# A change to a kernel

A Trainium2 kernel in Tile. Each change is traced through the code before it is run; then its result is given, and at the end why.

## The inputs

From the reference program:

~~~python
D_MODEL = 1024
BATCH = 1
SEQ = 1024
DEPTH = 2
DEC_BATCH = 8
DEC_SEQ = 1
PAST_LEN = 8192
PAGE_SIZE = 128
N_EVEN = (DEPTH + 1) // 2
N_ODD = DEPTH // 2
GLA_HEADS = 4
GLA_DK = D_MODEL // 2 // GLA_HEADS
GLA_DV = D_MODEL // GLA_HEADS
GLA_QK_WIDTH = GLA_HEADS * GLA_DK
GLA_V_WIDTH = GLA_HEADS * GLA_DV
GATE_RANK = 16
GATE_TEMP = 16.0
GLA_CHUNK = 64
SCONV_WIDTH = D_MODEL
SCONV_K = 3
CCONV_WIDTH = D_MODEL
CCONV_K = 31
RMS_EPS = 1e-6
LN_EPS = 1e-5
EVEN_SPLITS = (GLA_QK_WIDTH, GLA_QK_WIDTH, GLA_V_WIDTH, GLA_V_WIDTH, GATE_RANK,
               SCONV_WIDTH, SCONV_WIDTH, SCONV_WIDTH, SCONV_WIDTH)
EVEN_PROJ = sum(EVEN_SPLITS)
EVEN_MIX_WIDTH = GLA_V_WIDTH + SCONV_WIDTH
kernel_name = 'hybrid_gla_shortconv_conformer_decode_step'
_first_inputs = setup_inputs
_narrow_inputs = setup_inputs
~~~

The reference program's inputs, by name, type and shape:

~~~text
x_prompt: float32 [1, 1024, 1024]
x_sample: float32 [8, 1, 1024]
state_gla: float32 [1, 8, 4, 128, 256]
state_sconv: float32 [1, 8, 2, 1024]
state_cconv: float32 [1, 8, 30, 1024]
norm_g: float32 [2, 1024]
w_in_a: float32 [1, 1024, 7184]
w_gate_up: float32 [1, 16, 512]
b_gate_up: float32 [1, 512]
gla_norm_g: float32 [1, 256]
w_sconv: float32 [1, 3, 1024]
w_out_a: float32 [1, 2048, 1024]
w_in_c: float32 [1, 1024, 3072]
b_in_c: float32 [1, 3072]
w_dwconv: float32 [1, 31, 1024]
b_dwconv: float32 [1, 1024]
ln_g: float32 [1, 1024]
ln_b: float32 [1, 1024]
w_out_c: float32 [1, 1024, 1024]
b_out_c: float32 [1, 1024]
final_norm_g: float32 [1024]
~~~

## The kernel

This version passes the check below. Parts that the changes do not touch are left out, as marked.

~~~python
from contextlib import ExitStack
import concourse.bass as bass
import concourse.tile as tile
from concourse import mybir
from concourse._compat import with_exitstack
F32 = mybir.dt.float32
F32R = mybir.dt.float32r
I32 = mybir.dt.int32
AF = mybir.ActivationFunctionType
ALU = mybir.AluOpType
PSUM = bass.MemoryType.PSUM
DRAM = bass.MemoryType.DRAM
P = 128
NP = 1024
ND = 8
NT = NP + ND
CH = [(0, 384), (384, 384), (768, 264)]
KT = 8
H = 4
DV = 256
RANK = 16
RS = 80
VW = DV + RANK
PAD = 30
QS = 128.0 ** -0.5
EPS = 1e-6
LEPS = 1e-5
PAR = {}
_o = 0
for _n, _w in (("g0", 8), ("g1", 8), ("bgu", 4), ("gn", 2), ("wsc", 24), ("bic", 24), ("wdw", 248), ("bdw", 8),
               ("lng", 8), ("lnb", 8), ("boc", 8), ("fg", 8), ("eps", 4)):
    PAR[_n] = _o
    _o += _w
NPAR = _o
CONV = "dp dd pd pp dd dd pp dd".split()
HALVES = ()
DVE_PACE, POOL_PACE = (3.0, 2.69), (3.66, 2.89)
LNEXP, LOG, SILU, SIGMOID = "natural_log_exp_and_others", "natural_log", "silu_and_others", "sigmoid_and_others"
MU_ADD, VAR_ADD = (2,), (0, 1, 2)
FINAL_AT = (1, 0, 1)
HEAD_AT = (6, 3, 1)
OSQ_WAIT, STATE_AT = 4, 1
CENTER_POOL = ((1, 7), (0, 4, 5, 6), (3, 4, 6, 7))
SQ_POOL = ((0, 6), (1, 2, 5, 6, 7), (0, 1, 4, 5))
RMS_AT, RMS_WAIT, GATES_AT = 3, 7, 4
V_ACT = 2
W_AT = (3, 4)
STAGE_AT, BUILD_AT = 4, 10
STRASSEN = range(3, 15)
RING_STAGED, OWN_STAGED = 11, 16
ORDER = "hxw"
GATE_DVE = ((1, 4, 5, 7), (2,), (2, 6))
@with_exitstack
def hybrid_step(ctx, tc, xT, wv, wa, wup, woa, wic, woc, par, ident_d, mask_d, smask_d, sgla, ssc, scc,
                y_o, glap_o, scp_o, ccp_o, glas_o, scs_o, ccs_o):
    nc = tc.nc
    pe, act, dve, pool, sp = nc.tensor, nc.scalar, nc.vector, nc.gpsimd, nc.sync
    ctx.enter_context(tc.manual_schedule(engines={mybir.EngineType.Activation}))
    const = ctx.enter_context(tc.tile_pool(name="const", bufs=1))
    abig = ctx.enter_context(tc.tile_pool(name="abig", bufs=1))
    wp = ctx.enter_context(tc.tile_pool(name="wp", bufs=3))
    ring = ctx.enter_context(tc.tile_pool(name="ring", bufs=25))
    mmp = ctx.enter_context(tc.tile_pool(name="mmp", bufs=4, space=PSUM))
    gp = ctx.enter_context(tc.tile_pool(name="gp", bufs=4, space=PSUM))
    dram = ctx.enter_context(tc.tile_pool(name="dram", bufs=1, space=DRAM))
    cnt = [0]
    def nm(s):
        cnt[0] += 1
        return f"{s}{cnt[0]}"
    def T(shape, dt=F32, s="t"):
        return ring.tile(shape, dt, tag="t", name=nm(s))
    def mm_t():
        return mmp.tile([P, 512], F32, tag="mm", name=nm("mm"))
    def g_t():
        return gp.tile([P, 512], F32, tag="g", name=nm("g"))
    loaded = [None]
    def tables(name):
        if loaded[0] != name:
            act.preload_act_table_set(name)
            loaded[0] = name
    prm = const.tile([P, NPAR], F32, tag="prm", name="prm")
    ident = const.tile([P, P], F32, tag="ident", name="ident")
    mask = const.tile([P, P], I32, tag="mask", name="mask")
    wup_r = const.tile([P, 512], F32R, tag="misc", name="wup_r")[0:RS, :]
    ones_r = const.tile([P, P], F32R, tag="ones", name="ones")
    ones = ones_r.bitcast(F32)
    scp_t = const.tile([P, KT, 2], F32, tag="scp", name="scp_t")
    def pcol(n, i):
        return prm[:, PAR[n] + i:PAR[n] + i + 1]
    o_d = dram.tile([KT, P, NT], F32, tag="o_d", name="o_d")
    y_d = dram.tile([KT, P, NT], F32, tag="y_d", name="y_d")
    x1_d = dram.tile([KT, P, NT], F32, tag="x1_d", name="x1_d")
    dec_d = dram.tile([H, 3, ND, P], F32, tag="dec_d", name="dec_d")
    wh_d = dram.tile([4 * KT, P, KT * P], F32, tag="wh_d", name="wh_d")
    wl_d = dram.tile([4 * KT, P, KT * P], F32, tag="wl_d", name="wl_d")
    jobs = []
    def tick():
        for job in list(jobs):
            if job[1] > 0:
                job[1] -= 1
                continue
            try:
                job[1] = next(job[0]) or 0
            except StopIteration:
                jobs.remove(job)
    def start(gen, wait=0):
        jobs.append([gen, wait])
    def finish():
        while jobs:
            tick()
    def flat(src):
        return src.rearrange("p k c -> p (k c)")
    plan = []
    def plan_w(key, src, e, where=wp):
        plan.append((key, flat(src), src.shape[1] * src.shape[2], e, where))
    def plan_v(h, where=wp):
        for j in range(2):
            plan_w(("v", h, j), wv[h][:, j * 4:(j + 1) * 4, :], pool if h else dve, where)
    def plan_a(i):
        plan_w(("a", i), wa[i], pool)
    plan_v(0)
    plan_v(1, ring)
# ... lines 123 to 129 left out
    def blocks_of(q):
        return [(32, 16), (24, 40)][q % 2][0] + q // 2, [(32, 16), (24, 40)][q % 2][1] + q // 2
    for q in range(2 * KT):
        m0, m1 = blocks_of(q)
        if q in STRASSEN:
            for part, src in (("w0", flat(wa[m0])), ("s0", flat(wa[m1])), ("s1", None), ("w1", None)):
                plan.append(((part, q), src, KT * P, pool, wp))
        else:
            plan_a(m0)
            plan_a(m1)
    staged = [wic[j + i] for i in range(KT) for j in (8, 0)] + [wic[16 + i] for i in range(KT)] + list(
        woc[f] for f in range(KT))
    owned = list(range(RING_STAGED, RING_STAGED + OWN_STAGED))
    for f in range(KT):
        for j in (0, 1):
            plan_w(("o", f, j), woa[f, j], pool)
            if owned:
                plan.append((("stage", owned[0]), flat(staged[owned.pop(0)]), KT * P, pool, wp))
    keys = [("c", j + i) for i in range(KT) for j in (8, 0)] + [("c", 16 + i) for i in range(KT)] + [
        ("f", f) for f in range(KT)]
    for i, key in enumerate(keys):
        if i < RING_STAGED + OWN_STAGED:
            plan.append((key, i, KT * P, None, None))
        else:
            plan_w(key, staged[i], pool)
    raws, parts, used, sums_of = [], [], [0], {}
    def stage_weights():
        for i, src in enumerate(staged[:RING_STAGED]):
            r, h, l = T([P, KT * P], s="pw"), T([P, KT * P], F32R, s="ph"), T([P, KT * P], F32R, s="pl")
            sp.dma_start(out=r, in_=flat(src))
            yield 0
            act.activation(h, r, AF.Copy)
            pool.tensor_tensor(out=l, in0=r, in1=h.bitcast(F32), op=ALU.subtract)
            sp.dma_start(out=wh_d[i], in_=h.bitcast(F32))
            sp.dma_start(out=wl_d[i], in_=l.bitcast(F32))
            yield 0
    def load_ahead(i):
        while len(raws) < min(i, len(plan)):
            _, src, n, e, _ = plan[len(raws)]
            if e is None or src is None:
                raws.append(None)
                continue
            raw = wp.tile([P, 1088], F32, tag="raw", name=nm("wr"), bufs=2)
            sp.dma_start(out=raw[:, :n], in_=src)
            raws.append(raw)
    def split_ahead(i):
        while len(parts) < min(i, len(plan)):
            load_ahead(len(parts) + 2)
            key, src, n, e, where = plan[len(parts)]
            raw = raws[len(parts)]
            if key[0] == "s0":
                pair_sums(key[1])
            if key[0] in ("s0", "s1"):
                raw = sums_of[key[1]][key[0] == "s1"]
            elif key[0] == "w1":
                raw = raws[len(parts) - 2]
            if e is None:
                h = wp.tile([P, 1088], F32R, tag="wh", name=nm("wh"))
                l = wp.tile([P, 1088], F32R, tag="wl", name=nm("wl"))
                sp.dma_start(out=h[:, :n].bitcast(F32), in_=wh_d[src])
                sp.dma_start(out=l[:, :n].bitcast(F32), in_=wl_d[src])
                parts.append((h, l))
                continue
            if where is ring:
                h, l = T([P, n], F32R, s="wh"), T([P, n], F32R, s="wl")
            else:
                h = wp.tile([P, 1088], F32R, tag="wh", name=nm("wh"))
                l = wp.tile([P, 1088], F32R, tag="wl", name=nm("wl"))
            act.activation(h[:, :n], raw[:, :n], AF.Copy)
            e.tensor_tensor(out=l[:, :n], in0=raw[:, :n], in1=h[:, :n].bitcast(F32), op=ALU.subtract)
            parts.append((h, l))
            if key[0] == "stage":
                sp.dma_start(out=wh_d[key[1]], in_=h[:, :n].bitcast(F32))
                sp.dma_start(out=wl_d[key[1]], in_=l[:, :n].bitcast(F32))
    def pair_sums(q):
        if q not in sums_of:
            e0 = next(i for i, p in enumerate(plan) if p[0] == ("w0", q))
            load_ahead(e0 + 2)
            a, b = raws[e0], raws[e0 + 1]
            s0, s1 = T([P, KT * P], s="s0"), T([P, KT * P], s="s1")
            lo, hi = slice(0, 512), slice(512, 1024)
            dve.tensor_tensor(out=s0[:, lo], in0=b[:, lo], in1=b[:, hi], op=ALU.add)
            dve.tensor_tensor(out=s0[:, hi], in0=s0[:, lo], in1=a[:, lo], op=ALU.subtract)
            dve.tensor_tensor(out=s1[:, lo], in0=a[:, lo], in1=b[:, lo], op=ALU.subtract)
            dve.tensor_tensor(out=s1[:, hi], in0=a[:, hi], in1=s0[:, hi], op=ALU.subtract)
            sums_of[q] = s0, s1
    def W(*key, ahead=2):
        while plan[used[0]][0][0] == "stage":
            used[0] += 1
        i = used[0]
        assert plan[i][0] == key, (plan[i][0], key)
        used[0] += 1
        split_ahead(i + 1 + ahead)
        return parts[i]
    def new_a(s):
        return [abig.tile([P, 2 * KT, n], F32R, tag=f"A{c}", name=nm(s)) for c, (_, n) in enumerate(CH)]
    def unit(c, terms, mid=None, into=None, part=(True, True)):
        out = mm_t()[:, :CH[c][1]] if into is None else into
        seq = [(t, p) for p in ORDER for t in terms] if ORDER[0] != "k" else [(t, p) for t in terms for p in ORDER[1:]]
        for i, ((wh, wl, xh, xl), p) in enumerate(seq):
            pe.matmul(out, wl if p == "w" else wh, xl if p == "x" else xh, start=(into is None and i == 0),
                      stop=(part[1] and i == len(seq) - 1))
            if mid and i == mid[0]:
                mid[1]()
        return out
    def a_terms(w, a, c):
        h, l = w
        return [(h[:, k * P:(k + 1) * P], l[:, k * P:(k + 1) * P], a[c][:, k, :], a[c][:, KT + k, :])
                for k in range(KT)]
    def units(w, a):
        for c in range(3):
            yield c, slice(CH[c][0], CH[c][0] + CH[c][1]), unit(c, a_terms(w, a, c))
            tick()
    xk = [T([P, NT], s="x") for _ in range(KT)]
    xf = [T([P, 4, P], s="xf") for _ in range(2)]
    A = new_a("A")
    def split_x(c, k, src, lo, hi):
        act.activation(A[c][:, k, lo:hi], src, AF.Copy, scale=pcol("g0", k))
        dve.scalar_tensor_tensor(out=A[c][:, KT + k, lo:hi], in0=src, scalar=pcol("g0", k),
                                 in1=A[c][:, k, lo:hi].bitcast(F32), op0=ALU.mult, op1=ALU.subtract)
    def load_x(k, lo, hi):
        sp.dma_start(out=xk[k][:, lo:hi], in_=xT[:, k, lo:hi])
    load_ahead(1)
    sp.dma_start(out=prm, in_=par)
    for j in range(2):
        load_ahead(j + 1)
        sp.dma_start(out=xf[j], in_=xT[:, j * 4:j * 4 + 4, 0:P])
    parts_of = [(0, P, CH[0][1]), (1, 0, CH[1][1]), (2, 0, CH[2][1])]
    for c, lo, hi in parts_of:
# ... lines 259 to 266 left out
    def split_rest():
        for c, lo, hi in parts_of:
            for k in range(KT):
                split_x(c, k, xk[k][:, CH[c][0] + lo:CH[c][0] + hi], lo, hi)
                if c and k % 4 == 3:
                    yield
    sp.dma_start(out=ident, in_=ident_d)
    sp.dma_start(out=mask, in_=mask_d)
    smask = T([P, NT], s="smask")
    sp.dma_start(out=smask, in_=smask_d)
# ... lines 277 to 283 left out
    def v_proj(h):
        w, width = [W("v", h, j, ahead=2 - j if h else 1 - j) for j in range(2)], VW if h == 0 else DV
        V = [T([P, 4, DV], s="V") for _ in range(2)]
# ... lines 287 to 314 left out
    def v_dec(h, vd):
        ps = g_t()
        vT[h] = const.tile([P, 2, ND], F32, tag="vT", name=nm("vT"), bufs=3)
        for hf in range(2):
            pe.transpose(ps[:, hf * ND:(hf + 1) * ND], vd[:, hf * P:(hf + 1) * P], ident[:ND, :ND])
        act.activation(vT[h].rearrange("p a t -> p (a t)"), ps[:, 0:2 * ND], AF.Copy)
        yield
    def rstd_chain(ps, out, inv_n, eps_i):
        tables(LNEXP)
        act.activation(out, ps, AF.Ln, bias=pcol("eps", eps_i), scale=inv_n)
        act.activation(ps, ps, AF.Identity, bias=pcol("eps", 2 + eps_i), scale=-0.5 * inv_n)
        act.activation(out, out, AF.Exp, scale=-0.5)
        dve.tensor_tensor(out=ps, in0=ps, in1=out, op=ALU.mult)
        dve.tensor_tensor(out=ps, in0=ps, in1=out, op=ALU.mult)
        dve.scalar_tensor_tensor(out=out, in0=ps, scalar=1.5, in1=out, op0=ALU.add, op1=ALU.mult)
    def colsum(terms, c):
        lo, n = CH[c]
        ps = g_t()
        for i, t in enumerate(terms):
            pe.matmul(ps[:, :n], ones, t, start=(i == 0), stop=(i == len(terms) - 1))
        return ps[:, :n]
    def in_parts(t):
        h, l = T([P, NT], F32R, s="sh"), T([P, NT], F32R, s="sl")
        act.activation(h, t, AF.Copy)
        pool.tensor_tensor(out=l, in0=t, in1=h.bitcast(F32), op=ALU.subtract)
        return h, l
    def colsum_parts(hl, c):
        lo, n = CH[c]
        ps = g_t()
        for i, t in enumerate(hl):
            pe.matmul(ps[:, :n], ones_r, t[:, lo:lo + n], start=(i == 0), stop=(i == 1))
        return ps[:, :n]
# ... lines 347 to 365 left out
        for c, (lo, n) in enumerate(CH):
# ... lines 367 to 385 left out
    G = {}
    def gates(h):
        la = T([P, NT], s="la")
        tm = T([P, NT], s="tm")
        for lo, n in CH:
# ... lines 391 to 396 left out
        act.activation(tm, tm, AF.Exp, scale=-1.0)
# ... lines 398 to 404 left out
        act.activation(E1, b, AF.Exp, scale=1.0 / 16)
# ... lines 406 to 411 left out
        act.activation(E2, b, AF.Exp, scale=-1.0 / 16)
        act.activation(E3, E3, AF.Exp, scale=1.0 / 16)
        sm = const.tile([P, 32], F32, tag="sm", name=nm("sm"), bufs=2)
# ... lines 415 to 424 left out
    def kq_proj(h):
        qe, ke, kd, sm = G[h]
        for c, s, ps in units(W("a", 4 + h), A):
            dve.tensor_tensor(out=ke[:, s], in0=ps, in1=ke[:, s], op=ALU.mult)
            dve.tensor_tensor(out=kd[:, s], in0=ps, in1=kd[:, s], op=ALU.mult)
        for c, s, ps in units(W("a", h), A):
            dve.scalar_tensor_tensor(out=qe[:, s], in0=ps, scalar=QS, in1=qe[:, s], op0=ALU.mult, op1=ALU.mult)
    SG = {}
    def gla(h, V):
        qe, ke, kd, sm = G[h]
        dq = const.tile([P, 3, ND], F32, tag="dq", name=nm("dq"), bufs=2)
# ... lines 436 to 460 left out
        ps = g_t()
# ... lines 462 to 464 left out
        sp.dma_start(out=dec_d[h].rearrange("j b d -> (j b) d"), in_=dqT)
# ... lines 466 to 471 left out
        s0 = [T([P, ND, P], s="s0") for _ in range(2)]
        for hf in range(2):
            sp.dma_start(out=s0[hf], in_=sgla[h, hf])
        yield
        S = [T([P, 4, DV], s="S") for _ in range(2)]
# ... lines 477 to 491 left out
        sp.dma_start(out=glap_o[h], in_=sv(7))
        o = [T([P, NT], s="o") for _ in range(2)]
        for Q in range(2):
            for hf in range(2):
                ps = g_t()
                hs = slice(hf * P, (hf + 1) * P)
                for j in range(4):
                    p_ = Q * 4 + j
                    lo = Q * 512 + j * P
                    pe.matmul(ps[:, j * P:(j + 1) * P], V[Q][:, j, hs], scT[:, Q, j * P:(j + 1) * P],
                              start=True, stop=(p_ == 0))
                    if p_ > 0:
                        pe.matmul(ps[:, j * P:(j + 1) * P], sv(p_ - 1)[:, hs], qe[:, lo:lo + P], start=False, stop=True)
                act.activation(o[hf][:, Q * 512:(Q + 1) * 512], ps, AF.Copy)
            yield
        for hf in range(2):
            pool.tensor_tensor(out=s0[hf], in0=s0[hf], in1=abc, op=ALU.mult)
            for b in range(ND):
                dve.scalar_tensor_tensor(out=s0[hf][:, b, :], in0=kbc[:, b, :], scalar=vT[h][:, hf, b:b + 1],
                                         in1=s0[hf][:, b, :], op0=ALU.mult, op1=ALU.add)
            sp.dma_start(out=glas_o[h, hf], in_=s0[hf])
        yield
        pr = kbc
        for hf in range(2):
            pool.tensor_tensor(out=pr, in0=s0[hf], in1=qbc, op=ALU.mult)
            dve.tensor_reduce(out=o[hf][:, NP:], in_=pr, axis=mybir.AxisListType.X, op=ALU.add)
        sq = T([P, NT], s="osq")
        rso = T([P, NT], s="rso")
# ... lines 520 to 522 left out
        hl = in_parts(sq)
        yield OSQ_WAIT
        for c, (lo, n) in enumerate(CH):
            rstd_chain(colsum_parts(hl, c), rso[:, lo:lo + n], 1.0 / DV, 0)
        for hf in range(2):
            dve.scalar_tensor_tensor(out=o[hf], in0=o[hf], scalar=pcol("gn", hf), in1=rso, op0=ALU.mult, op1=ALU.mult)
            dve.tensor_tensor(out=o[hf], in0=o[hf], in1=SG[h, hf], op=ALU.mult)
            sp.dma_start(out=o_d[2 * h + hf], in_=o[hf])
    def g_proj(h):
        for hf in range(2):
            sg = T([P, NT], s="sg")
            for c, s, ps in units(W("a", 8 + 2 * h + hf), A):
                dve.tensor_tensor(out=sg[:, s], in0=ps, in1=rs[:, s], op=ALU.mult)
            tables(SILU)
            act.activation(sg, sg, AF.Silu)
            SG[h, hf] = sg
    start(split_rest())
    tick()
    start(input_rms(), RMS_AT)
    Vs = [v_proj(0)]
    start(gates(0), GATES_AT)
    Vs.append(v_proj(1))
    for h in range(H):
        kq_proj(h)
# ... lines 547 to 550 left out
        if h + 2 < H:
            Vs.append(v_proj(h + 2))
    sscs = const.tile([P, KT, 2, ND], F32, tag="ident", name="sscs")
    scs_t = const.tile([P, KT, 2, ND], F32, tag="mask", name="scs_t")
    sp.dma_start(out=sscs, in_=ssc)
    cupd = const.tile([P, 2, KT, ND], F32, tag="al", name="cupd")
    cu_t, pd = cupd[:, 0], cupd[:, 1]
    late = const.tile([P, 512], F32, tag="misc", name="late")
    cf = late[:, 0:KT * 32].rearrange("p (k r j) -> p k r j", k=KT, r=2)
    ccp_t = late[:, KT * 32:KT * (32 + PAD)].rearrange("p (k j) -> p k j", k=KT)
    def conv_state():
        for j in range(2):
            st = T([P, 4, PAD, ND], s="cst")
            pr = T([P, 4, PAD, ND], s="cpr")
            sp.dma_start(out=st, in_=scc[:, j * 4:j * 4 + 4])
            sp.dma_start(out=ccs_o[:, j * 4:j * 4 + 4, 0:PAD - 1, :], in_=st[:, :, 1:PAD, :])
            yield 1
            for i in range(4):
                w = prm[:, PAR["wdw"] + (j * 4 + i) * 31:PAR["wdw"] + (j * 4 + i) * 31 + PAD]
                pool.tensor_tensor(out=pr[:, i], in0=st[:, i], in1=w.unsqueeze(2).to_broadcast([P, PAD, ND]), op=ALU.mult)
                dve.tensor_reduce(out=pd[:, j * 4 + i, :], in_=pr[:, i].rearrange("p j b -> p b j"),
                                  axis=mybir.AxisListType.X, op=ALU.add)
                yield
        bdw = prm[:, PAR["bdw"]:PAR["bdw"] + KT]
        dve.tensor_tensor(out=pd, in0=pd, in1=bdw.unsqueeze(2).to_broadcast([P, KT, ND]), op=ALU.add)
        wd = prm[:, PAR["wdw"]:PAR["wdw"] + KT * 31].rearrange("p (k j) -> p k j", j=31)
        ev, od = wd[:, :, 0:31:2], wd[:, :, 1:30:2]
        dve.tensor_tensor(out=cf[:, :, 0, 0:15], in0=od, in1=ev[:, :, 0:15], op=ALU.subtract)
        dve.tensor_scalar(out=cf[:, :, 0, 15:16], in0=ev[:, :, 15:16], scalar1=-1.0, scalar2=None, op0=ALU.mult)
        dve.tensor_tensor(out=cf[:, :, 1, 1:16], in0=od, in1=ev[:, :, 1:16], op=ALU.subtract)
        dve.tensor_scalar(out=cf[:, :, 1, 0:1], in0=ev[:, :, 0:1], scalar1=-1.0, scalar2=None, op0=ALU.mult)
    TQ, T1 = {}, {}
    def build_t():
        n = CH[0][1]
        for k in range(4):
            a, b = T([P, 2 * n], s="xa"), T([P, 2 * n], s="xb")
            for t, kk in ((a, k), (b, k + 4)):
                sp.dma_start(out=t, in_=xT[:, kk, 0:2 * n])
                act.activation(t, t, AF.Copy, scale=pcol("g0", kk))
            ts = [T([P, 2, n], F32R, s="tq") for _ in range(3)]
            tf = T([P, 2 * n], s="tf")
            f = [tf[:, :n], tf[:, n:], b[:, :n]]
            yield
            dve.tensor_tensor(out=f[1], in0=b[:, n:], in1=a[:, n:], op=ALU.subtract)
            dve.tensor_tensor(out=a[:, n:], in0=a[:, n:], in1=a[:, :n], op=ALU.subtract)
            dve.tensor_tensor(out=f[0], in0=b[:, n:], in1=a[:, n:], op=ALU.subtract)
            dve.tensor_tensor(out=f[2], in0=b[:, :n], in1=f[0], op=ALU.subtract)
            for j in range(3):
                act.activation(ts[j][:, 0, :], f[j], AF.Copy)
                pool.tensor_tensor(out=ts[j][:, 1, :], in0=f[j], in1=ts[j][:, 0, :].bitcast(F32), op=ALU.subtract)
            for j in range(3):
                TQ[j + 2, k] = ts[j]
            T1[k] = a[:, n:]
            yield
    built = build_t()
    start(built, BUILD_AT)
    def first_pair():
        while any(job[0] is built for job in jobs):
            tick()
        for k in range(4):
            act.activation(A[1][:, k, :], T1[k], AF.Copy)
            dve.tensor_tensor(out=A[1][:, KT + k, :], in0=T1[k], in1=A[1][:, k, :].bitcast(F32), op=ALU.subtract)
    def put_back():
        lo, n = CH[1]
        for k in range(4):
            if k % 2 == 0:
                x = T([P, 2, n], s="xp")
                sp.dma_start(out=x, in_=xT[:, k:k + 2, lo:lo + n])
            split_x(1, k, x[:, k % 2], 0, n)
    def x_quarter(c, k0):
        return [(A[c][:, k0 + k, :], A[c][:, KT + k0 + k, :]) for k in range(4)]
    def product(w, half, xs):
        h, l = w
        out = mm_t()[:, :CH[0][1]]
        for i, (p, k) in enumerate((p, k) for p in ORDER for k in range(4)):
            ws = slice((half * 4 + k) * P, (half * 4 + k + 1) * P)
            pe.matmul(out, (l if p == "w" else h)[:, ws], xs[k][p == "x"], start=(i == 0), stop=(i == 11))
        tick()
        return out
    def add(out, ps, t):
        dve.tensor_tensor(out=out, in0=ps, in1=t, op=ALU.add)
    def pair_products(q, take, d0, d1, done):
        n = CH[0][1]
        e0 = used[0]
        w0 = W("w0", q)
        s0, s1 = W("s0", q, ahead=1), W("s1", q, ahead=0)
        if q == STRASSEN[0]:
            first_pair()
        u = T([P, 2, n], s="u2")
        r00, r01 = d0[0][:, d0[1]:d0[1] + n], d0[0][:, d0[1] + n:d0[1] + 2 * n]
        r10, r11 = d1[0][:, d1[1]:d1[1] + n], d1[0][:, d1[1] + n:d1[1] + 2 * n]
        tq = lambda j: [(TQ[j, k][:, 0, :], TQ[j, k][:, 1, :]) for k in range(4)]
        act.activation(u[:, 0], product(w0, 0, x_quarter(0, 0)), AF.Copy)
        take(0, 2, unit(2, a_terms(w0, A, 2)))
        add(r00, product(w0, 1, x_quarter(0, 4)), u[:, 0])
        w1 = W("w1", q, ahead=0)
        add(u[:, 1], product(s0, 1, tq(2)), u[:, 0])
        p5 = product(s0, 0, x_quarter(1, 0))
        add(r01, p5, u[:, 1])
        split_ahead(e0 + 5)
        add(r10, product(s1, 0, tq(3)), u[:, 1])
        add(r11, p5, r10)
        take(1, 2, unit(2, a_terms(w1, A, 2)))
        add(r10, product(w1, 1, tq(4)), r10)
        done(1, slice(0, 2 * n))
        if q + 1 in STRASSEN:
            pair_sums(q + 1)
        add(r01, product(s1, 1, x_quarter(1, 4)), r01)
        done(0, slice(0, 2 * n))
    def pair_units(q, take, *_):
        for m, j in enumerate(blocks_of(q)):
            i = used[0]
            left = next((k for k, p in enumerate(plan[i + 1:]) if p[0][0] == "w0"), 9)
            for c, s, ps in units(W("a", j, ahead=min(2, left)), A):
                take(m, c, ps)
    Bm = []
    def gated_parts(k, src=None):
        if src is None:
            src = T([P, NT], s="yl")
            sp.dma_start(out=src, in_=y_d[k])
        bh = T([P, NT], F32R, s="bh")
        bl = T([P, NT], F32R, s="bl")
        act.activation(bh, src, AF.Copy)
        (pool, dve)[k % 2].tensor_tensor(out=bl, in0=src, in1=bh.bitcast(F32), op=ALU.subtract)
        Bm.append((bh, bl))
    def all_parts():
        for k in range(KT - 1):
            gated_parts(k)
            yield
    for i in range(KT):
        cs = T([P, NT], s="cs")
        ch = T([P, 2 + NT], s="ch")
        pool.memset(ch[:, 0:2], 0.0)
        cuts = [slice(lo, lo + n) for lo, n in CH]
        def take_ch(m, c, ps):
            s = cuts[c]
            if m:
                dve.tensor_tensor(out=ch[:, s.start + 2:s.stop + 2], in0=ps, in1=cs[:, s], op=ALU.mult)
            else:
                dve.tensor_tensor(out=cs[:, s], in0=ps, in1=rs2[:, s], op=ALU.mult)
        def done_ch(m, s):
            if m == 0:
                dve.tensor_tensor(out=cs[:, s], in0=cs[:, s], in1=rs2[:, s], op=ALU.mult)
                d = ch[:, s.start + 2:s.stop + 2]
                dve.tensor_tensor(out=d, in0=d, in1=cs[:, s], op=ALU.mult)
        def take_gz(m, c, ps):
            s = cuts[c]
            dve.tensor_tensor(out=(gt, zs)[m][:, s], in0=ps, in1=rs[:, s], op=ALU.mult)
        def done_gz(m, s):
            t = (gt, zs)[m]
            dve.tensor_tensor(out=t[:, s], in0=t[:, s], in1=rs[:, s], op=ALU.mult)
        q = 2 * i
        (pair_products if q in STRASSEN else pair_units)(q, take_ch, (cs, 0), (ch, 2), done_ch)
        w3 = [pcol("wsc", i * 3 + j) for j in range(3)]
        y = cs
        act.activation(y[:, :NP], ch[:, 0:NP], AF.Copy, scale=w3[0])
        for j in (1, 2):
            dve.scalar_tensor_tensor(out=y[:, :NP], in0=ch[:, j:j + NP], scalar=w3[j], in1=y[:, :NP],
                                     op0=ALU.mult, op1=ALU.add)
        act.activation(y[:, NP:], sscs[:, i, 0, :], AF.Copy, scale=w3[0])
        dve.scalar_tensor_tensor(out=y[:, NP:], in0=sscs[:, i, 1, :], scalar=w3[1], in1=y[:, NP:],
                                 op0=ALU.mult, op1=ALU.add)
        dve.scalar_tensor_tensor(out=y[:, NP:], in0=ch[:, NP + 2:], scalar=w3[2], in1=y[:, NP:],
                                 op0=ALU.mult, op1=ALU.add)
        pool.tensor_copy(scp_t[:, i, :], ch[:, NP:NP + 2])
        pool.tensor_copy(scs_t[:, i, 0, :], sscs[:, i, 1, :])
        pool.tensor_copy(scs_t[:, i, 1, :], ch[:, NP + 2:])
        gt = T([P, NT], s="gt")
        zs = T([P, NT], s="zs")
        if i == KT - 1:
            put_back()
            start(all_parts(), 1)
        (pair_products if q + 1 in STRASSEN else pair_units)(q + 1, take_gz, (gt, 0), (zs, 0), done_gz)
        tables(SILU)
        act.activation(zs, zs, AF.Silu)
        pool.tensor_tensor(out=y, in0=y, in1=gt, op=ALU.mult)
        pool.tensor_tensor(out=y, in0=y, in1=zs, op=ALU.mult)
        if i < KT - 1:
            sp.dma_start(out=y_d[i], in_=y)
    sp.dma_start(out=scp_o, in_=scp_t)
    sp.dma_start(out=scs_o, in_=scs_t)
    finish()
    gated_parts(KT - 1, y)
    O = new_a("O")
    for c, (lo, n) in enumerate(CH):
        for j in range(4):
            t = T([P, 2, 384], s="ol")
            sp.dma_start(out=t[:, :, :n], in_=o_d[2 * j:2 * j + 2, :, lo:lo + n].rearrange("k p n -> p k n"))
            act.activation(O[c][:, 2 * j:2 * j + 2, :], t[:, :, :n], AF.Copy)
            dve.tensor_tensor(out=O[c][:, KT + 2 * j:KT + 2 * j + 2, :], in0=t[:, :, :n],
                              in1=O[c][:, 2 * j:2 * j + 2, :].bitcast(F32), op=ALU.subtract)
    x1 = []
    ss1 = T([P, NT], s="ss1")
    X = []
    def x1_stat(c):
        lo, n = CH[c]
        rstd_chain(colsum([ss1[:, lo:lo + n]], c), ss1[:, lo:lo + n], 1.0 / 1024, 0)
    def x1_norm(c):
        lo, n = CH[c]
        s = slice(lo, lo + n)
        for k in range(KT):
            dve.scalar_tensor_tensor(out=x1[k][:, s], in0=x1[k][:, s], scalar=pcol("g1", k), in1=ss1[:, s],
                                     op0=ALU.mult, op1=ALU.mult)
            act.activation(X[c][:, k, :], x1[k][:, s], AF.Copy)
            (dve, pool)[k % 2].tensor_tensor(out=X[c][:, KT + k, :], in0=x1[k][:, s], in1=X[c][:, k, :].bitcast(F32),
                                             op=ALU.subtract)
    start(conv_state(), STATE_AT)
    start(stage_weights(), STAGE_AT)
    def y_terms(w, c):
        s = slice(CH[c][0], CH[c][0] + CH[c][1])
        return [(w[0][:, k * P:(k + 1) * P], w[1][:, k * P:(k + 1) * P], Bm[k][0][:, s], Bm[k][1][:, s])
                for k in range(KT)]
    for f in range(KT):
        xt = T([P, NT], s="x1")
        sp.dma_start(out=xt, in_=xT[:, f, :])
        x1.append(xt)
        last = f == KT - 1
        wo = W("o", f, 0)
        sums = [None] * 3
        if not last:
            for c in range(3):
                sums[c] = unit(c, a_terms(wo, O, c), part=(True, False))
                tick()
        wy = W("o", f, 1, ahead=1 if last else 2)
        for c, (lo, n) in enumerate(CH):
            s = slice(lo, lo + n)
            if last:
                ps = unit(c, y_terms(wy, c) + a_terms(wo, O, c), (20, lambda c=c: x1_stat(c - 1)) if c else None)
            else:
                ps = unit(c, y_terms(wy, c), into=sums[c])
                tick()
            dve.tensor_tensor(out=xt[:, s], in0=ps, in1=xt[:, s], op=ALU.add)
            if f == 0:
# ... lines 784 to 788 left out
            if last:
                sp.dma_start(out=x1_d[f][:, s], in_=xt[:, s])
                if c == 1:
                    finish()
                    X = new_a("X")
                    x1_norm(0)
                elif c == 2:
                    x1_norm(1)
        if not last:
            sp.dma_start(out=x1_d[f], in_=xt)
    tt = [None] * KT
    bg = {dve: [], pool: []}
    def taps(i):
        wd = prm[:, PAR["wdw"] + i * 31:PAR["wdw"] + (i + 1) * 31]
        return lambda j: wd[:, 2 * j:2 * j + 1], lambda r, j: cf[:, i, r, j:j + 1]
    cms, ready = {}, set()
    def conv_sum(e, i, u, lo, hi):
        n = hi - lo
        ev, _ = taps(i)
# ... lines 808 to 810 left out
        e.tensor_tensor(out=us, in0=u[:, 0, lo:hi + 15], in1=u[:, 1, lo:hi + 15], op=ALU.add)
        yield (0.65, 1.2)[e is pool] * n / 512
        if e is dve:
            acc = g_t()[:, :n]
            act.activation(acc, us[:, 0:n], AF.Identity, scale=ev(0), bias=pcol("bdw", i))
# ... lines 816 to 827 left out
    def joined(e, i, lo):
        other = dve if e is pool else pool
        while (i, lo) not in ready:
            drain(other, 0.1)
        return cms[i, lo]
    def conv_diff(e, i, u, lo, hi):
        n = hi - lo
        _, df = taps(i)
# ... lines 836 to 862 left out
    sums = {}
# ... lines 864 to 876 left out
    def drain(e, budget, half=1):
        q = bg[e]
        while q and budget > 0 and q[0][1] <= half:
            try:
                budget -= next(q[0][0])
            except StopIteration:
                q.pop(0)
    def background(c, z=0):
        drain(dve, CH[c][1] / 384 * DVE_PACE[z])
        drain(pool, CH[c][1] / 384 * POOL_PACE[z])
    def conv(i, u):
        cuts = ((0, 256), (256, 512)) if i in HALVES else ((0, 512),)
        for h, (lo, hi) in enumerate(cuts):
            for fn, e in ((conv_sum, CONV[i][0]), (conv_diff, CONV[i][1])):
                e = pool if e == "p" else dve
                bg[e].append((fn(e, i, u, lo, hi), h))
    def perm(t, lo, hi):
        return t[:, :, lo:hi].rearrange("p r m -> p m r")
    def pairs(t):
        return t.rearrange("p (m r) -> p m r", r=2)
    for i in range(KT):
        sg = T([P, NT], s="sig")
        for c, s, ps in units(W("c", 8 + i), X):
# ... lines 900 to 907 left out
        for c, s, ps in units(W("c", i), X):
# ... lines 909 to 921 left out
    sp.dma_start(out=ccp_o, in_=ccp_t)
    sp.dma_start(out=ccs_o[:, :, PAD - 1, :], in_=cu_t)
    ZS = [None] * KT
    M = [None] * 3
    mean, var = {}, {}
    def ln_mu(c):
        lo, n = CH[c]
        ts = [t[1][:, lo:lo + n] for t in sums.values()]
        if c in MU_ADD:
            dve.tensor_tensor(out=ts[0], in0=ts[0], in1=ts[1], op=ALU.add)
            ts = ts[:1]
        mu = colsum(ts, c)
        mean[c] = T([P, 384], s="nmu")[:, :n]
        act.activation(mean[c], mu, AF.Copy, scale=-1.0 / 1024)
    def ln_center(c):
        lo, n = CH[c]
# ... lines 938 to 950 left out
    def ln_var(c):
        vs = [var[c][:, 0], var[c][:, 1]]
        if c in VAR_ADD:
            dve.tensor_tensor(out=vs[0], in0=vs[0], in1=vs[1], op=ALU.add)
            vs = vs[:1]
        rstd_chain(colsum(vs, c), mean[c], 1.0 / 1024, 1)
    def ln_act(c):
        s = slice(CH[c][0], CH[c][0] + CH[c][1])
        tables(SILU)
        for k in range(KT):
            dve.tensor_tensor(out=tt[k][:, s], in0=tt[k][:, s], in1=mean[c], op=ALU.mult)
            act.activation(tt[k][:, s], tt[k][:, s], AF.Silu, scale=pcol("lng", k), bias=pcol("lnb", k))
            if k < KT - 2:
                ln_gate(c, k)
    def ln_gate(c, k):
        s = slice(CH[c][0], CH[c][0] + CH[c][1])
        (dve if k in GATE_DVE[c] else pool).tensor_tensor(out=tt[k][:, s], in0=tt[k][:, s], in1=ZS[k][:, s], op=ALU.mult)
    def ln_split(c):
        ln_gate(c, KT - 2)
        ln_gate(c, KT - 1)
        lo, n = CH[c]
        s = slice(lo, lo + n)
        M[c] = abig.tile([P, 2 * KT, n], F32R, tag=f"A{c}", name=nm("M"))
        for k in range(KT):
            act.activation(M[c][:, k, :], tt[k][:, s], AF.Copy)
            dve.tensor_tensor(out=M[c][:, KT + k, :], in0=tt[k][:, s], in1=M[c][:, k, :].bitcast(F32),
                              op=ALU.subtract)
    def splits():
        split_ahead(len(parts) + 1)
    def conv_end(half):
        for _ in range(2):
            drain(dve, 1e9, half)
            drain(pool, 1e9, half)
    after = {('z', 4, 2): [(conv_end, 1)],
# ... lines 985 to 994 left out
             ('f', 2, 0): [(ln_split, 2)]}
    def hooks(*key):
        for fn, *args in after.pop(key, ()):
            fn(*args)
# ... lines 999 to 1002 left out
        for c, (lo, n) in enumerate(CH):
# ... lines 1004 to 1011 left out
    FP = (1, 5, 6)
    sqs = {}
    def out_c(c, f, w):
        lo, n = CH[c]
        s = slice(lo, lo + n)
        xt = x2[f]
        ps = unit(c, a_terms(w, M, c))
# ... lines 1019 to 1030 left out
    def final(c):
        lo, n = CH[c]
# ... lines 1033 to 1037 left out
        Y = abig.tile([P, KT, n], F32, tag=f"A{max(c - 1, 0)}", name=nm("Y")) if c else None
# ... lines 1039 to 1067 left out
_OUTS = [(P, KT, NT), (H, P, DV), (P, KT, 2), (P, KT, PAD), (H, 2, P, ND, P), (P, KT, 2, ND), (P, KT, PAD, ND)]
OUT_NAMES = [f"out_{i}_dram" for i in range(len(_OUTS))]
def _layout(inp):
    import numpy as np
    def cols(a):
        return a.reshape(-1, P).T
    x = np.concatenate([inp["x_prompt"][0], inp["x_sample"][:, 0]], axis=0)
    xT = x.T.reshape(KT, P, NT).transpose(1, 0, 2)
    def blocks(w):
        kk, n = w.shape
        return w.reshape(kk // P, P, n // P, P).transpose(2, 1, 0, 3)
    w = inp["w_in_a"][0]
    q, k, v, g, al, hb, gb, gc, zb = np.split(w, np.cumsum([512, 512, 1024, 1024, 16, 1024, 1024, 1024])[:8], axis=1)
    wa = np.concatenate([blocks(t) for t in (q, k, g, hb, gb, gc, zb)], axis=0)
# ... lines 1082 to 1085 left out
    eps = np.tile(np.array([[EPS, LEPS, -0.5 * EPS, -0.5 * LEPS]], np.float32), (P, 1))
# ... lines 1087 to 1098 left out
        np.eye(P, dtype=np.float32), mask, smask, inp["state_gla"][0].reshape(ND, H, P, 2, P).transpose(1, 3, 4, 0, 2),
# ... lines 1100 to 1102 left out
def kernel(**inputs):
# ... lines 1104 to 1108 left out
    for i, a in enumerate(_layout({k: np.asarray(v) for k, v in inputs.items()})):
# ... lines 1110 to 1112 left out
        args.append(nc.dram_tensor(name, a.shape, mybir.dt.from_np(a.dtype), kind="ExternalInput").ap())
    args = [args[0], args[1:1 + H], *args[1 + H:]]
    for n, shape in zip(OUT_NAMES, _OUTS):
        args.append(nc.dram_tensor(n, shape, F32, kind="ExternalOutput").ap())
# ... lines 1117 to 1129 left out
~~~

## The check

Each version is built for the chip and then run in the instruction-level simulator with its race detector on. The run must end, and the outputs must be finite and agree with the reference within bounds. A version can fail by a data race, a semaphore race, a deadlock, NaN or inf, wrong values, a read of memory that it has not written, or a refusal by the build. The simulator fills memory that was never written with NaN and refuses most reads of bytes that still belong to an earlier tile. Tile gives a tile its slot at its first write; tiles of one tag take their slots in the order in which the code first writes them, while other ready work may be reordered; a deadlock over slots is found when the kernel is built.

## Change 1, to the kernel above

~~~diff
--- before.py
+++ after.py
@@ -45,9 +45,9 @@
 RMS_AT, RMS_WAIT, GATES_AT = 3, 7, 4
 V_ACT = 2
 W_AT = (3, 4)
-STAGE_AT, BUILD_AT = 4, 10
+STAGE_AT, BUILD_AT = (12, 7), 6
 STRASSEN = range(3, 15)
-RING_STAGED, OWN_STAGED = 11, 16
+EARLY, STAGED = 6, 24
 ORDER = "hxw"
 GATE_DVE = ((1, 4, 5, 7), (2,), (2, 6))
 @with_exitstack
@@ -87,12 +87,11 @@
     scp_t = const.tile([P, KT, 2], F32, tag="scp", name="scp_t")
     def pcol(n, i):
         return prm[:, PAR[n] + i:PAR[n] + i + 1]
-    o_d = dram.tile([KT, P, NT], F32, tag="o_d", name="o_d")
-    y_d = dram.tile([KT, P, NT], F32, tag="y_d", name="y_d")
+    o_d = [dram.tile([P, 2 * KT, n], F32, tag=f"o_d{c}", name=f"o_d{c}") for c, (_, n) in enumerate(CH)]
+    y_d = dram.tile([KT - 1, 2, P, NT], F32, tag="y_d", name="y_d")
     x1_d = dram.tile([KT, P, NT], F32, tag="x1_d", name="x1_d")
     dec_d = dram.tile([H, 3, ND, P], F32, tag="dec_d", name="dec_d")
-    wh_d = dram.tile([4 * KT, P, KT * P], F32, tag="wh_d", name="wh_d")
-    wl_d = dram.tile([4 * KT, P, KT * P], F32, tag="wl_d", name="wl_d")
+    wl_d = dram.tile([STAGED, P, KT * P], F32, tag="wl_d", name="wl_d")
     jobs = []
     def tick():
         for job in list(jobs):
@@ -132,41 +131,38 @@
     for q in range(2 * KT):
         m0, m1 = blocks_of(q)
         if q in STRASSEN:
-            for part, src in (("w0", flat(wa[m0])), ("s0", flat(wa[m1])), ("s1", None), ("w1", None)):
-                plan.append(((part, q), src, KT * P, pool, wp))
+            for part, src, e in (("w0", flat(wa[m0]), dve), ("s0", flat(wa[m1]), pool), ("s1", None, pool),
+                                 ("w1", None, dve)):
+                plan.append(((part, q), src, KT * P, e, wp))
         else:
             plan_a(m0)
             plan_a(m1)
     staged = [wic[j + i] for i in range(KT) for j in (8, 0)] + [wic[16 + i] for i in range(KT)] + list(
         woc[f] for f in range(KT))
-    owned = list(range(RING_STAGED, RING_STAGED + OWN_STAGED))
     for f in range(KT):
-        for j in (0, 1):
+        for j in (1, 0) if f == 0 else (0, 1):
             plan_w(("o", f, j), woa[f, j], pool)
-            if owned:
-                plan.append((("stage", owned[0]), flat(staged[owned.pop(0)]), KT * P, pool, wp))
     keys = [("c", j + i) for i in range(KT) for j in (8, 0)] + [("c", 16 + i) for i in range(KT)] + [
         ("f", f) for f in range(KT)]
     for i, key in enumerate(keys):
-        if i < RING_STAGED + OWN_STAGED:
-            plan.append((key, i, KT * P, None, None))
+        if i < STAGED:
+            plan.append((key, flat(staged[i]), KT * P, i, wp))
         else:
             plan_w(key, staged[i], pool)
     raws, parts, used, sums_of = [], [], [0], {}
-    def stage_weights():
-        for i, src in enumerate(staged[:RING_STAGED]):
-            r, h, l = T([P, KT * P], s="pw"), T([P, KT * P], F32R, s="ph"), T([P, KT * P], F32R, s="pl")
-            sp.dma_start(out=r, in_=flat(src))
+    def stage_weights(lo, hi):
+        for i in range(lo, hi):
+            r, h = T([P, KT * P], s="pw"), T([P, KT * P], F32R, s="ph")
+            sp.dma_start(out=r, in_=flat(staged[i]))
             yield 0
             act.activation(h, r, AF.Copy)
-            pool.tensor_tensor(out=l, in0=r, in1=h.bitcast(F32), op=ALU.subtract)
-            sp.dma_start(out=wh_d[i], in_=h.bitcast(F32))
-            sp.dma_start(out=wl_d[i], in_=l.bitcast(F32))
+            dve.tensor_tensor(out=r, in0=r, in1=h.bitcast(F32), op=ALU.subtract)
+            sp.dma_start(out=wl_d[i], in_=r)
             yield 0
     def load_ahead(i):
         while len(raws) < min(i, len(plan)):
             _, src, n, e, _ = plan[len(raws)]
-            if e is None or src is None:
+            if src is None:
                 raws.append(None)
                 continue
             raw = wp.tile([P, 1088], F32, tag="raw", name=nm("wr"), bufs=2)
@@ -183,24 +179,17 @@
                 raw = sums_of[key[1]][key[0] == "s1"]
             elif key[0] == "w1":
                 raw = raws[len(parts) - 2]
-            if e is None:
-                h = wp.tile([P, 1088], F32R, tag="wh", name=nm("wh"))
-                l = wp.tile([P, 1088], F32R, tag="wl", name=nm("wl"))
-                sp.dma_start(out=h[:, :n].bitcast(F32), in_=wh_d[src])
-                sp.dma_start(out=l[:, :n].bitcast(F32), in_=wl_d[src])
-                parts.append((h, l))
-                continue
             if where is ring:
                 h, l = T([P, n], F32R, s="wh"), T([P, n], F32R, s="wl")
             else:
                 h = wp.tile([P, 1088], F32R, tag="wh", name=nm("wh"))
                 l = wp.tile([P, 1088], F32R, tag="wl", name=nm("wl"))
             act.activation(h[:, :n], raw[:, :n], AF.Copy)
-            e.tensor_tensor(out=l[:, :n], in0=raw[:, :n], in1=h[:, :n].bitcast(F32), op=ALU.subtract)
+            if isinstance(e, int):
+                sp.dma_start(out=l[:, :n].bitcast(F32), in_=wl_d[e])
+            else:
+                e.tensor_tensor(out=l[:, :n], in0=raw[:, :n], in1=h[:, :n].bitcast(F32), op=ALU.subtract)
             parts.append((h, l))
-            if key[0] == "stage":
-                sp.dma_start(out=wh_d[key[1]], in_=h[:, :n].bitcast(F32))
-                sp.dma_start(out=wl_d[key[1]], in_=l[:, :n].bitcast(F32))
     def pair_sums(q):
         if q not in sums_of:
             e0 = next(i for i, p in enumerate(plan) if p[0] == ("w0", q))
@@ -214,8 +203,6 @@
             dve.tensor_tensor(out=s1[:, hi], in0=a[:, hi], in1=s0[:, hi], op=ALU.subtract)
             sums_of[q] = s0, s1
     def W(*key, ahead=2):
-        while plan[used[0]][0][0] == "stage":
-            used[0] += 1
         i = used[0]
         assert plan[i][0] == key, (plan[i][0], key)
         used[0] += 1
@@ -236,8 +223,8 @@
         h, l = w
         return [(h[:, k * P:(k + 1) * P], l[:, k * P:(k + 1) * P], a[c][:, k, :], a[c][:, KT + k, :])
                 for k in range(KT)]
-    def units(w, a):
-        for c in range(3):
+    def units(w, a, cs=(0, 1, 2)):
+        for c in cs:
             yield c, slice(CH[c][0], CH[c][0] + CH[c][1]), unit(c, a_terms(w, a, c))
             tick()
     xk = [T([P, NT], s="x") for _ in range(KT)]
@@ -527,7 +514,12 @@
         for hf in range(2):
             dve.scalar_tensor_tensor(out=o[hf], in0=o[hf], scalar=pcol("gn", hf), in1=rso, op0=ALU.mult, op1=ALU.mult)
             dve.tensor_tensor(out=o[hf], in0=o[hf], in1=SG[h, hf], op=ALU.mult)
-            sp.dma_start(out=o_d[2 * h + hf], in_=o[hf])
+            high = SG[h, hf].bitcast(F32R)
+            act.activation(high, o[hf], AF.Copy)
+            pool.tensor_tensor(out=o[hf], in0=o[hf], in1=SG[h, hf], op=ALU.subtract)
+            for c, (lo, n) in enumerate(CH):
+                sp.dma_start(out=o_d[c][:, 2 * h + hf, :], in_=SG[h, hf][:, lo:lo + n])
+                sp.dma_start(out=o_d[c][:, KT + 2 * h + hf, :], in_=o[hf][:, lo:lo + n])
     def g_proj(h):
         for hf in range(2):
             sg = T([P, NT], s="sg")
@@ -553,6 +545,15 @@
     sscs = const.tile([P, KT, 2, ND], F32, tag="ident", name="sscs")
     scs_t = const.tile([P, KT, 2, ND], F32, tag="mask", name="scs_t")
     sp.dma_start(out=sscs, in_=ssc)
+    wsc = prm[:, PAR["wsc"]:PAR["wsc"] + 3 * KT].rearrange("p (k j) -> p k j", j=3)
+    def old_taps():
+        pool.tensor_copy(scs_t[:, :, 0, :], sscs[:, :, 1, :])
+        for j in range(2):
+            pool.tensor_tensor(out=sscs[:, :, j, :], in0=sscs[:, :, j, :],
+                               in1=wsc[:, :, j:j + 1].to_broadcast([P, KT, ND]), op=ALU.mult)
+        pool.tensor_tensor(out=sscs[:, :, 0, :], in0=sscs[:, :, 0, :], in1=sscs[:, :, 1, :], op=ALU.add)
+        yield
+    start(old_taps(), 3)
     cupd = const.tile([P, 2, KT, ND], F32, tag="al", name="cupd")
     cu_t, pd = cupd[:, 0], cupd[:, 1]
     late = const.tile([P, 512], F32, tag="misc", name="late")
@@ -602,6 +603,7 @@
                 TQ[j + 2, k] = ts[j]
             T1[k] = a[:, n:]
             yield
+    start(stage_weights(0, EARLY), STAGE_AT[0])
     built = build_t()
     start(built, BUILD_AT)
     def first_pair():
@@ -634,8 +636,6 @@
         e0 = used[0]
         w0 = W("w0", q)
         s0, s1 = W("s0", q, ahead=1), W("s1", q, ahead=0)
-        if q == STRASSEN[0]:
-            first_pair()
         u = T([P, 2, n], s="u2")
         r00, r01 = d0[0][:, d0[1]:d0[1] + n], d0[0][:, d0[1] + n:d0[1] + 2 * n]
         r10, r11 = d1[0][:, d1[1]:d1[1] + n], d1[0][:, d1[1] + n:d1[1] + 2 * n]
@@ -660,23 +660,18 @@
     def pair_units(q, take, *_):
         for m, j in enumerate(blocks_of(q)):
             i = used[0]
-            left = next((k for k, p in enumerate(plan[i + 1:]) if p[0][0] == "w0"), 9)
-            for c, s, ps in units(W("a", j, ahead=min(2, left)), A):
+            left = next((k for k, p in enumerate(plan[i + 1:]) if p[0][0] == "s0"), 9)
+            for c, s, ps in units(W("a", j, ahead=min(2, left)), A, (0, 2, 1) if q == 2 * KT - 1 else (0, 1, 2)):
                 take(m, c, ps)
+                if q + 1 == STRASSEN[0] and m and c == 1:
+                    pair_sums(q + 1)
+                    first_pair()
     Bm = []
-    def gated_parts(k, src=None):
-        if src is None:
-            src = T([P, NT], s="yl")
-            sp.dma_start(out=src, in_=y_d[k])
-        bh = T([P, NT], F32R, s="bh")
-        bl = T([P, NT], F32R, s="bl")
-        act.activation(bh, src, AF.Copy)
-        (pool, dve)[k % 2].tensor_tensor(out=bl, in0=src, in1=bh.bitcast(F32), op=ALU.subtract)
-        Bm.append((bh, bl))
     def all_parts():
         for k in range(KT - 1):
-            gated_parts(k)
-            yield
+            Bm.append([T([P, NT], F32R, s="b") for _ in range(2)])
+            for j in range(2):
+                sp.dma_start(out=Bm[k][j].bitcast(F32), in_=y_d[k, j])
     for i in range(KT):
         cs = T([P, NT], s="cs")
         ch = T([P, 2 + NT], s="ch")
@@ -703,42 +698,45 @@
         (pair_products if q in STRASSEN else pair_units)(q, take_ch, (cs, 0), (ch, 2), done_ch)
         w3 = [pcol("wsc", i * 3 + j) for j in range(3)]
         y = cs
-        act.activation(y[:, :NP], ch[:, 0:NP], AF.Copy, scale=w3[0])
-        for j in (1, 2):
-            dve.scalar_tensor_tensor(out=y[:, :NP], in0=ch[:, j:j + NP], scalar=w3[j], in1=y[:, :NP],
-                                     op0=ALU.mult, op1=ALU.add)
-        act.activation(y[:, NP:], sscs[:, i, 0, :], AF.Copy, scale=w3[0])
-        dve.scalar_tensor_tensor(out=y[:, NP:], in0=sscs[:, i, 1, :], scalar=w3[1], in1=y[:, NP:],
-                                 op0=ALU.mult, op1=ALU.add)
-        dve.scalar_tensor_tensor(out=y[:, NP:], in0=ch[:, NP + 2:], scalar=w3[2], in1=y[:, NP:],
-                                 op0=ALU.mult, op1=ALU.add)
-        pool.tensor_copy(scp_t[:, i, :], ch[:, NP:NP + 2])
-        pool.tensor_copy(scs_t[:, i, 0, :], sscs[:, i, 1, :])
-        pool.tensor_copy(scs_t[:, i, 1, :], ch[:, NP + 2:])
+        def conv3(i, y, ch, w3):
+            act.activation(y[:, :NP], ch[:, 0:NP], AF.Copy, scale=w3[0])
+            act.activation(y[:, NP:], sscs[:, i, 0, :], AF.Copy)
+            pool.tensor_copy(scp_t[:, i, :], ch[:, NP:NP + 2])
+            pool.tensor_copy(scs_t[:, i, 1, :], ch[:, NP + 2:])
+            yield 1
+            for j, n in ((1, NP), (2, NT)):
+                dve.scalar_tensor_tensor(out=y[:, :n], in0=ch[:, j:j + n], scalar=w3[j], in1=y[:, :n],
+                                         op0=ALU.mult, op1=ALU.add)
+                yield 1
+        start(conv3(i, y, ch, w3))
         gt = T([P, NT], s="gt")
         zs = T([P, NT], s="zs")
         if i == KT - 1:
             put_back()
-            start(all_parts(), 1)
+            all_parts()
         (pair_products if q + 1 in STRASSEN else pair_units)(q + 1, take_gz, (gt, 0), (zs, 0), done_gz)
         tables(SILU)
         act.activation(zs, zs, AF.Silu)
         pool.tensor_tensor(out=y, in0=y, in1=gt, op=ALU.mult)
         pool.tensor_tensor(out=y, in0=y, in1=zs, op=ALU.mult)
         if i < KT - 1:
-            sp.dma_start(out=y_d[i], in_=y)
+            high = gt.bitcast(F32R)
+            act.activation(high, y, AF.Copy)
+            pool.tensor_tensor(out=y, in0=y, in1=gt, op=ALU.subtract)
+            sp.dma_start(out=y_d[i, 0], in_=gt)
+            sp.dma_start(out=y_d[i, 1], in_=y)
     sp.dma_start(out=scp_o, in_=scp_t)
     sp.dma_start(out=scs_o, in_=scs_t)
     finish()
-    gated_parts(KT - 1, y)
+    Bm.append([T([P, NT], F32R, s="b") for _ in range(2)])
+    for lo, n in CH:
+        s = slice(lo, lo + n)
+        act.activation(Bm[-1][0][:, s], y[:, s], AF.Copy)
+        dve.tensor_tensor(out=Bm[-1][1][:, s], in0=y[:, s], in1=Bm[-1][0][:, s].bitcast(F32), op=ALU.subtract)
     O = new_a("O")
-    for c, (lo, n) in enumerate(CH):
+    for c in (0, 2, 1):
         for j in range(4):
-            t = T([P, 2, 384], s="ol")
-            sp.dma_start(out=t[:, :, :n], in_=o_d[2 * j:2 * j + 2, :, lo:lo + n].rearrange("k p n -> p k n"))
-            act.activation(O[c][:, 2 * j:2 * j + 2, :], t[:, :, :n], AF.Copy)
-            dve.tensor_tensor(out=O[c][:, KT + 2 * j:KT + 2 * j + 2, :], in0=t[:, :, :n],
-                              in1=O[c][:, 2 * j:2 * j + 2, :].bitcast(F32), op=ALU.subtract)
+            sp.dma_start(out=O[c][:, j * 4:j * 4 + 4, :].bitcast(F32), in_=o_d[c][:, j * 4:j * 4 + 4, :])
     x1 = []
     ss1 = T([P, NT], s="ss1")
     X = []
@@ -755,7 +753,7 @@
             (dve, pool)[k % 2].tensor_tensor(out=X[c][:, KT + k, :], in0=x1[k][:, s], in1=X[c][:, k, :].bitcast(F32),
                                              op=ALU.subtract)
     start(conv_state(), STATE_AT)
-    start(stage_weights(), STAGE_AT)
+    start(stage_weights(EARLY, STAGED), STAGE_AT[1])
     def y_terms(w, c):
         s = slice(CH[c][0], CH[c][0] + CH[c][1])
         return [(w[0][:, k * P:(k + 1) * P], w[1][:, k * P:(k + 1) * P], Bm[k][0][:, s], Bm[k][1][:, s])
@@ -765,19 +763,27 @@
         sp.dma_start(out=xt, in_=xT[:, f, :])
         x1.append(xt)
         last = f == KT - 1
-        wo = W("o", f, 0)
         sums = [None] * 3
-        if not last:
-            for c in range(3):
-                sums[c] = unit(c, a_terms(wo, O, c), part=(True, False))
-                tick()
-        wy = W("o", f, 1, ahead=1 if last else 2)
-        for c, (lo, n) in enumerate(CH):
+        if f == 0:
+            wy, wo = W("o", f, 1), W("o", f, 0, ahead=1)
+            for ks in (slice(0, KT - 1), slice(KT - 1, KT)):
+                for c in (0, 2, 1):
+                    sums[c] = unit(c, y_terms(wy, c)[ks], into=sums[c], part=(True, False))
+                    tick()
+        else:
+            wo = W("o", f, 0)
+            if not last:
+                for c in range(3):
+                    sums[c] = unit(c, a_terms(wo, O, c), part=(True, False))
+                    tick()
+            wy = W("o", f, 1, ahead=1 if last else 2)
+        for c in (0, 2, 1) if f == 0 else range(3):
+            lo, n = CH[c]
             s = slice(lo, lo + n)
             if last:
                 ps = unit(c, y_terms(wy, c) + a_terms(wo, O, c), (20, lambda c=c: x1_stat(c - 1)) if c else None)
             else:
-                ps = unit(c, y_terms(wy, c), into=sums[c])
+                ps = unit(c, y_terms(wy, c) if f else a_terms(wo, O, c), into=sums[c])
                 tick()
             dve.tensor_tensor(out=xt[:, s], in0=ps, in1=xt[:, s], op=ALU.add)
             if f == 0:
~~~

### Trace

1. Hunks in diff order.
 - Constants: `STAGE_AT` becomes `(12, 7)`, `BUILD_AT` 6, and `EARLY, STAGED = 6, 24` appear.
 - DRAM: `o_d` becomes three tiles [P, 16, n], `y_d` becomes [7, 2, P, NT], `wh_d` goes, `wl_d` has 24 rows.
 - Plan: engines for the Strassen parts change, "stage" entries go, o(0,1) precedes o(0,0), and "c" entries carry an int `e`.
 - `stage_weights(lo, hi)` takes two ring tiles `r, h` instead of three. `split_ahead` computes h and loads l from `wl_d[e]`.
 - `gla` stores high and low parts, using `SG` as the high buffer.
 - `old_taps` is a new Pool job on `sscs` and `scs_t`.
 - `first_pair` moves into `pair_units`; `conv3` becomes a job.
 - `all_parts` becomes 14 DMA loads at once; the last `Bm` pair is built by chunk; `O` is loaded by DMA.
 - Output loop: f=0 is reordered, giving more ticks, and `stage_weights(EARLY, STAGED)` starts with wait 7.

2. Plan and `W` order. Does the f=0 order agree? `for j in (1, 0) if f == 0 else (0, 1)` puts ("o",0,1) first, and the loop calls `W("o", f, 1)` and then `W("o", f, 0, ahead=1)`. The assert holds. For f=1..7 the order 0, 1 matches. "c" keys 0 to 23 have int `e` with a real `src`, so `load_ahead` makes a raw tile, and `isinstance(e, int)` picks the DMA. The `w1` case still takes `raws[len(parts) - 2]`, before any int is reached.

3. Is `wl_d` written before it is read? Rows 0..5 come from the early job and rows 6..23 from the late one. The first int entry is split only once `W` reaches plan index near ("o",7,·). `W("o",7,1,ahead=1)` splits row 0, written long before. Later rows are read after the `finish()` in f=7, c=1. The DRAM tile dependency orders write and read. Shapes are [P,1024] on both sides.

4. `conv3` and the product into `y`. Does `pool.tensor_tensor(out=y, in0=y, in1=gt...)` come after the last tap? `conv3` runs on ticks 1, 3 and 5 because of `yield 1`. `pair_units` gives 6 ticks and `pair_products` 7. All taps are traced first. The arguments `i, y, ch, w3` are bound at the call, so rebinding does no harm.

5. `old_taps`: with wait 3 it runs at tick 4, inside the 6 ticks of q=0, and `conv3(0)` first reads `sscs[:, 0, 0, :]` in q=1. `scs_t[:, :, 0, :]` is copied before the multiplies. The sum w0·s0 + w1·s1 lands in row 0, and the j=2 tap with n=NT adds the new column, so the values agree. Pool operands are all SBUF. `scs_t` takes the slot of `mask`; the last reads of `mask` lie in `gla` lines left out, so that slot wait is not settled from the print.

6. `gla` and `y_d` stores: `high` aliases `SG[h, hf]`, which has been read by the multiply just before. The activation writes it rounded, and Pool subtracts it from `o[hf]` in place. `o_d[c]` row 2h+hf holds the high part and row 8+2h+hf the low one; `O[c]` reads rows j·4..j·4+4 for j=0..3, all 16. `y_d[i, 0]` and `[i, 1]` cover i=0..6, and `all_parts` reads k=0..6, called at i=7 after i=6 stored. `Bm[7]` comes from SBUF. These close.

7. Ring slots. `ring` has `bufs=25`, all on tag "t". Which tiles live in the output loop? `Bm` holds 7·2 + 2 = 16, read by `y_terms` in every f, f=7 included. `ss1` is 1, used through `x1_norm`. `x1` keeps one tile per f, used after the loop. So in iteration f the resident count is 16 + 1 + (f+1) = 18 + f. At f=7 that is 25, exactly the ring.

8. When does the late staging run? `start(..., 7)` uses ticks 1..7 as waits. With `yield 0` each item takes two ticks: item m (0..17) loads `r` at tick 8+2m, and at tick 9+2m the ScalarE copy first writes `h`. The last item, m=17, runs at ticks 42 and 43. Ticks per iteration: f=0 gives 2·3 + 3 = 9; f=1 to f=6 give 6 each. So f=1 is ticks 10–15, f=2 16–21, f=3 22–27, f=4 28–33, f=5 34–39 and f=6 40–45.

9. Middle trip, f=5: resident 23, plus `r` and `h` is 25. It fits. The older version as a check on the count: 11 items from tick 5 at 6 ticks per f end at tick 26, in f=4, with resident 22 plus `r, h, l` = 25. That fits exactly, so the count does not disagree with the passing code. `conv_state` adds two tiles only through tick 13 (f=1): 19 + 4 = 23, fitting.

10. f=6: `xt = T(...)` is written by DMA before tick 40, so residents are 16 + 1 + 7 = 24. Tick 40 starts item m=16: `r` takes slot 25. Tick 41 traces `act.activation(h, r, AF.Copy)`, whose `h` needs a 26th slot. Can anything free one? `r` itself is read by this activation and the subtract after it, so it cannot go. `x1` and `ss1` live past the loop. `Bm` goes only after the f=7 matmuls.

11. Could f=7 matmuls run first and free `Bm`? They need ("o",7,1) split. At f=6 `W("o", 6, 0)` with ahead 2 reaches only ("o",7,0); `W("o", 6, 1)`, which splits ("o",7,1), is traced after tick 42. Its `act.activation(h[:, :n], raw...)` is behind the blocked copy, and `manual_schedule(engines={mybir.EngineType.Activation})` keeps ScalarE in the written order. Hence the copy waits for a slot, the slot waits for `Bm`, `Bm` waits for the f=7 matmuls, and those wait for a ScalarE instruction behind the copy. The same-tag order also lets no later tile overtake. The cycle is closed.

12. Could lines 784–788 relax it? They could add ring tiles but cannot end `Bm`, `x1` or `ss1` early, since printed later lines read all three.

13. Other places, briefly: the low parts in `wl_d` and `o_d` are now unrounded fp32, loaded through `bitcast(F32)`. They are already small residues, so any effect on values is tiny. The f=0 chunk order (0, 2, 1) holds three `mmp` tiles of four, as before.

14. Weighing: the slot cycle in f=6 (24 resident plus `r` and `h` against 25) rests on printed lines and occurs on every schedule, and it is met when the kernel is built, before any simulation. The `mask` slot question is only possible. The forecast is a deadlock over ring slots found by the build.

Verdict before the run: it deadlocks (chance of passing: 6 in 100).

### Result

The version deadlocked.

~~~text
DeadlockException: Deadlock detected!
Tile wr915_8172 (needed by I-8173, InstDMACopy from kernel.py::169) is waiting for a slot of tag 'raw' of pool 'wp' (bufs=2); all of that tag's slots are held by wr898_7986, wr908_8076.
Tile ph903_8018 (needed by I-8045, InstActivation from kernel.py::158) is waiting for a slot of tag 't' of pool 'ring' (bufs=25); all of that tag's slots are held by b751_6584, b752_6585, b753_6588, b754_6589, b755_6592, b756_6593, b757_6596, b758_6597, b759_6600, b760_6601, b761_6604, b762_6605, b763_6608, b764_6609, b780_6797, b781_6798, pw902_8017, ss1785_6820, x1786_6821, x1799_7005, x1821_7216, x1840_7408, x1859_7600, x1878_7792, x1897_7984.
If the tiles on a line above must be live at the same time, raise bufs= for their tag or give some of them another tag.
  line 1123, in kernel: with tile.TileContext(nc, schedule_with_timeline_sim=True) as tc:
~~~

## Trying a fix

Steps 10 and 11 found it: ph903 is `h` and pw902 is `r` in f=6. The 25 held slots are sixteen b tiles, ss1785, x1786 to x1897 (seven) and pw902. The eighteen late items must end by tick 39, four ticks earlier.

~~~diff
--- before.py
+++ after.py
@@ -46,5 +46,5 @@
 V_ACT = 2
 W_AT = (3, 4)
-STAGE_AT, BUILD_AT = (12, 7), 6
+STAGE_AT, BUILD_AT = (12, 3), 6
 STRASSEN = range(3, 15)
 EARLY, STAGED = 6, 24
~~~

Late items now use ticks 4 to 39. The last copy falls in f=5, where 23 resident tiles plus `r` and `h` make 25; f=6 needs 24 and f=7 needs 25, with no staging. Overlap with `conv_state` in f=0 and f=1 stays within the ring: at most 19 plus four, or 25 with both buffers renewed. The new risk is small; what follows f=6 has not been seen to build, so a hidden fault or a wrong value remains possible. Chance of passing: 83 in 100.

The patched version passed the check.

The run confirms that late staging starting after three waits no longer closes the slot cycle, and that the outputs agree; it was not run on a chip. The patch cures the fault. All 24 rows stay staged; late staging only starts four ticks earlier, beside more of `conv_state`. The forecast's "25 with both buffers renewed" is short: 19 + 4 + 4 = 27 if both jobs' pairs renew, and the extra tiles then wait for a release.

## Why change 1 failed

The rule, from the code and the message: in iteration f of the output loop the residents are 18 + f, and `stage_weights` adds two, so on a ring of 25 it must end by f=5. ScalarE keeps its written order under `manual_schedule`, so no later split can pass a copy that waits for its slot.

Before the change the late job had 11 items, and its last one needed three tiles in f=4, where 22 + 3 fits exactly. The change saved one tile per item but gave the job 18 items and a later start.

On a chip. The build stops while the instructions are being ordered, so no program exists and nothing reaches a chip.

The trace in hindsight. Steps 7 to 11 reached the real cause. Step 10 decided it.

Step 3 is false where it says "`W("o",7,1,ahead=1)` splits row 0": `W("o", f, 0)` at f=7 has the default `ahead=2` and already splits row 0; ("o",7,0) and ("o",7,1) are split by the two `W` calls of f=6. The row was still written long before, so nothing follows from the slip.

Step 12 rested on lines left out; the holder list shows no tile from them. Step 5 left the `mask` slot open: the message names no const tag, and the patched version keeps those lines and passes, which settles it. The low parts of step 13 are in the patched version too, and its values are within bounds.

To carry over. When a background job that takes ring slots is lengthened or slowed beside a loop that keeps one more tile per iteration, count its ticks to the iteration where its last item runs, and add residents plus its tiles there against `bufs`.
